# A change to a kernel

A Trainium2 kernel in raw Bass. Each change is traced through the code before it is run; then its result is given, and at the end why.

## The inputs

From the reference program:

~~~python
D_MODEL = 1024
BATCH = 1
SEQ = 256
DEPTH = 2
N_MIXERS = 2
N_HEADS = 8
HEAD_DIM = D_MODEL // N_HEADS
ATTN_WIDTH = N_HEADS * HEAD_DIM
BLOCK = 256
TOPK_BLOCKS = 3
QUERY_CHUNK = 32
CONV_WIDTH = 3
D_FF = int(math.ceil((8 * D_MODEL / 3) / 256) * 256)
N_ATTN_LAYERS = (DEPTH + 1) // 2
N_CONV_LAYERS = DEPTH // 2
EPS = 1e-6
N_A_LAYERS = DEPTH // 2
N_B_LAYERS = DEPTH - N_A_LAYERS
MIX_W = D_MODEL
MEM_LEN = 256
MEM_HEADS = 4
MEM_HEAD_DIM = 64
MEM_W = MEM_HEADS * MEM_HEAD_DIM
SEQ_MIX_W = MIX_W - MEM_W
HGRN_EXPAND = 128
HGRN_HEADS = SEQ_MIX_W // HGRN_EXPAND
HGRN_DK = HGRN_EXPAND
HGRN_DV = SEQ_MIX_W // HGRN_HEADS
HGRN_CHUNK = 64
SB_HEAD_DIM = 64
SB_HEADS = SEQ_MIX_W // SB_HEAD_DIM
SB_BLOCK = 128
A_IN_W = 4 * SEQ_MIX_W + MEM_W
B_IN_W = SEQ_MIX_W + MEM_W
N_GROUPS = 4
EXPERTS_PER_GROUP = 4
N_EXPERTS = N_GROUPS * EXPERTS_PER_GROUP
TOP_K_IN_GROUP = 2
D_EXPERT = 256
DEEPNORM_ALPHA = (2 * DEPTH) ** 0.25
DEEPNORM_BETA = (8 * DEPTH) ** -0.25
def setup_inputs(seed=0):
    out = dict(first_inputs(seed))
    for name, value in second_inputs(seed + 1).items():
        if name != "x":
            out[name + "_2"] = value
    return out
def setup_inputs(seed=0):
    import zlib
    import numpy as np
    out = dict(_drawn_inputs(seed))
    spreads = {}
    factors = {'norm_mix': 3.464,
     'norm_ffn': 4.515,
     'q_gain': 8.0,
     'k_gain': 8.0,
     'mem_2': 3.461,
     'a_gnorm_2': 8.0,
     'w_mem_kv_2': 2.999,
     'b_group_2': 8.0,
     'b_router_2': 8.0}
    for name, (base, spread) in spreads.items():
        noise = np.random.default_rng([zlib.crc32(name.encode()), seed]).standard_normal(out[name].shape)
        drawn = base * np.exp(spread * noise) if base else spread * noise
        out[name] = __import__('jax').numpy.asarray(drawn.astype(out[name].dtype))
    for name, factor in factors.items():
        out[name] = (out[name] * factor).astype(out[name].dtype)
    return out
~~~

## The kernel

This version passes the check below. Parts that the changes do not touch are left out, as marked.

~~~python
import math
from contextlib import ExitStack, contextmanager
import concourse.bass as bass
from concourse import mybir
F32 = mybir.dt.float32
F32R = mybir.dt.float32r
U8 = mybir.dt.uint8
I32 = mybir.dt.int32
ALU = mybir.AluOpType
ACT = mybir.ActivationFunctionType
AX = mybir.AxisListType
P = 128
S = 256
TT = S // P
D = 1024
KT = D // P
NC = 512
UK = 4
# ... lines 19 to 26 left out
GRP = 4
OVER = GRP - 1
NTILE = NEXP + OVER
# ... lines 30 to 38 left out
        self.sem, self.n, self.per, self.it = sem, 0, 0, None
    def value(self, ahead=0):
        return self.n + ahead if self.it is None else self.it * self.per + (self.n + ahead)
    def up(self, by=1):
        self.n += by
        return self.value()
# ... lines 45 to 73 left out
def build(nc, A, out):
    ctx = ExitStack()
    with ctx:
        def sb(name, shape, dt=F32):
            return ctx.enter_context(nc.sbuf_tensor(name, shape, dt))
        def sem(name):
            return ctx.enter_context(nc.semaphore(name))
# ... lines 81 to 86 left out
        FT = sb("features", [P, 20, S])
# ... lines 88 to 93 left out
        W = sb("scratch", [P, 41 * 256])
# ... lines 95 to 97 left out
        Z = sb("small", [P, 8 * 256])
        ah = sb("act_high", [P, 2, S], F32R)
        al = sb("act_low", [P, 2, S], F32R)
        ident = sb("ident", [P, P])
        ones = sb("ones", [P, P])
# ... lines 103 to 106 left out
        scol = sb("silu_c", [P, 8])
# ... lines 108 to 117 left out
        cring = W[:, 0:16 * 256].rearrange("p (s k n) -> p s k n", s=2, k=UK)
        accw = W[:, 16 * 256:32 * 256].rearrange("p (c n) -> p c n", n=NC)
        gb = W[:, 32 * 256:40 * 256].rearrange("p (g n) -> p g n", g=2)
        pfx = W[:, 0:6 * 256].rearrange("p (h t) -> p h t", h=HG)
        sfx = W[:, 6 * 256:12 * 256].rearrange("p (h t) -> p h t", h=HG)
        qd = W[:, 12 * 256:18 * 256].rearrange("p (h t) -> p h t", h=HG)
        kd = W[:, 18 * 256:24 * 256].rearrange("p (h t) -> p h t", h=HG)
        scD = W[:, 24 * 256:30 * 256].rearrange("p (h t) -> p h t", h=HG)
        scX = W[:, 30 * 256:33 * 256].rearrange("p (h t) -> p h t", h=HG)
        nstrict = W[:, 24 * 256:24 * 256 + 384]
        nones = W[:, 26 * 256:26 * 256 + P]
        mk = W[:, 33 * 256:37 * 256].rearrange("p (l b m) -> p l b m", l=2, b=2)
        mv = W[:, 37 * 256:41 * 256].rearrange("p (l t n) -> p l t n", l=2, t=2)
        lnv = W[:, 0:8 * 256].rearrange("p (g n) -> p g n", g=2)
        mstrict = W[:, 8 * 256:8 * 256 + 384]
        rw = W[:, 10 * 256:10 * 256 + 160].rearrange("p (k n) -> p k n", k=KT)
        rbias = W[:, 11 * 256:11 * 256 + 20]
        rt = W[:, 12 * 256:20 * 256]
# ... lines 136 to 144 left out
        rw_both = rt[:, 512:832].rearrange("p (k n) -> p k n", k=KT)
        rw_gained, rw_shifted = rw_both[:, :, 0:20], rw_both[:, :, 20:40]
        chosen_by = rt[:, 408:448].rearrange("p (t c) -> p t c", t=TT)
        uses, group_hot = chosen_by[:, :, 0:NEXP], chosen_by[:, :, NEXP:NEXP + GRP]
        least = rt[:, 2004:2020]
        in_windows = FT[:, :, :].rearrange("p (w a) t -> p w (a t)", a=4).rearrange("p w (k s) -> p w k s", s=P)
        ps = ctx.enter_context(nc.psum_tensor("ps", [P, 8, 512], F32))
        raw_loaded = [sem(f"raw_loaded{i}") for i in range(RAW)]
        cols_loaded = sem("cols_loaded")
# ... lines 154 to 160 stand in the diff
        mem_turned = sem("mem_turned")
        mem_high = sem("mem_high")
        mem_low = sem("mem_low")
        mem_stored = sem("mem_stored")
        mem_back = sem("mem_back")
        h_split = sem("h_split")
        l_split = sem("l_split")
        unit_used = sem("unit_used")
        act_step = sem("act_step")
        dve_step = sem("dve_step")
# ... lines 171 to 176 stand in the diff
        stat_ready = sem("stat_ready")
        x0_ready = sem("x0_ready")
        row0_ready = sem("row0_ready")
        xn_ready = sem("xn_ready")
        xt_ready = sem("xt_ready")
        v_ready = sem("v_ready")
# ... lines 183 to 249 left out
        scores_cleared = sem("scores_cleared")
        late_taken = sem("late_taken")
        row1_ready = sem("row1_ready")
        x0_summed = sem("x0_summed")
        x1_summed = sem("x1_summed")
# ... lines 255 to 266 stand in the diff
        def mod(which):
            return modA[:, 8 * which:8 * which + 8], modB[:, 8 * which:8 * which + 8]
        def shifted_parts(g):
            return Z[:, 512 * g:512 * g + 512].rearrange("p (k t) -> p k t", k=2)
        def ln_cols(kind, layer):
            o = C_LN + 32 * kind + 8 * layer
# ... lines 273 to 275 left out
        spare = FT[:, 16:20, :].rearrange("p k t -> p (k t)")
        def moba_wave(w):
            heads = []
            for h in (2 * w, 2 * w + 1):
                q, k, v = FT[:, h, :], FT[:, 8 + h, :], tv[:, :, h * P:(h + 1) * P]
                heads.append(dict(
                    scores=((0, P, q[:, 0:P], k[:, 0:P]), (P, 3 * P, q[:, P:S], k[:, 0:S])),
                    masked=(0, 2 * P), outs=((0, S, v[:, 0, :], 0), (P, S, v[:, 1, :], 2 * P))))
            return dict(heads=heads, w=3 * P, spans=((0, P), (P, 3 * P)), turns=((0, 0), (P, P), (2 * P, 2 * P)),
                        blk=2 * w, nb=2, rows=P, turned=[two_rows(x) for x in (W[:, 20 * 256:24 * 256], W[:, 16 * 256:20 * 256], spare, W[:, 20 * 256:24 * 256])],
                        prob=[two_rows(spare), tv[:, :, NC:2 * NC], two_rows(Z[:, 0:1024]), two_rows(Z[:, 1024:2048])][w])
        def mem_wave(l, w):
            heads = []
            for a in range(2):
                r = slice(64 * a, 64 * a + 64)
                q, k = FT[r, 18 + w, :], mk[r, l, w, :]
                v = mv[:, l, :, 128 * w + 64 * a:128 * w + 64 * a + 64]
                heads.append(dict(
                    scores=((0, S, q[:, 0:P], k), (S, 2 * S, q[:, P:S], k)), masked=(),
                    outs=((0, S, v[:, 0, :], 0), (0, S, v[:, 1, :], 2 * P))))
            places = [W[:, o * 256:o * 256 + 1024].rearrange("p (a c) -> p a c", a=2) for o in (16, 20)] if l else \
                [FT[:, 12:16, :].rearrange("p (a k) t -> p a (k t)", a=2), tv[:, :, 0:NC]]
            return dict(heads=heads, w=4 * P, spans=((0, S), (S, 2 * S)),
# ... lines 299 to 316 left out
        def sb_buf(w):
            x = FT[:, :, :].rearrange("p k t -> p (k t)")[:, 3072 + (w % 4) * 768:] if w % 4 < 2 else Z[:, (w % 4 - 2) * 1024:]
# ... lines 319 to 332 left out
        def block_decay(m):
# ... lines 334 to 336 left out
            return W[:, o:o + 1536 // m].rearrange("p (h b) -> p h b", h=HG)
# ... lines 338 to 344 left out
            return slice(3 * u, 3 * u + 3)
        def gather_bank(k):
            return ps[:, 4 + k // 2, (k % 2) * S:(k % 2 + 1) * S]
        def level_bank(l, u):
            return 4 + 2 * u
        @block.sync
# ... lines 351 to 371 stand in the diff
                u = n[0] + j
                slot = u % RAW
                if u >= RAW or hsp.it is not None:
                    sp.wait_ge(h_split, hsp.up())
                    sp.wait_ge(l_split, lsp.up())
                sp.dma_start(dst_a(raw[slot]), src_a).then_inc(raw_loaded[slot], 16)
                sp.dma_start(dst_b(raw[slot]), src_b).then_inc(raw_loaded[slot], 16)
# ... lines 379 to 384 left out
            def two_columns(wa, c0, wb, c1):
                va, vb = (w.rearrange("(k p) n -> p k n", p=P) for w in (wa, wb))
# ... lines 387 to 398 left out
            def ffn(chunks, gu, dn):
                gu(0, 0)
                n[0] += 2
                loops, rest = divmod(chunks - 1, 2)
                with looped(sp, loops, {hsp: 6, lsp: 6}) as it:
# ... lines 404 to 417 left out
            def moe(layer):
# ... lines 419 to 438 left out
                sp.wait_ge(over_ready, layer + 1)
# ... lines 440 to 451 left out
            for c in (0, 2, 1, 3, 4, 5):
                columns(A["w_qkv"][0], c * NC, NC)
                if c == 1:
                    for dst, src in ((ntri[:, :], A["k_ntri"]), (mcausal[:, :], A["k_causal"]),
                                     (levels_in, A["k_levels"])):
                        sp.dma_start(dst, src).then_inc(masks_loaded, 16)
# ... lines 458 to 468 left out
            sp.wait_ge(mem_low, 4)
            for kept, part in zip(mem_kept, (mem_h, mem_l)):
                sp.dma_start(kept, part[:, :, :].bitcast(F32)).then_inc(mem_stored, 16)
            for c0, c1 in ((4 * MIX, MIX), (MIX + FW, None), (0, None), (NC, 2 * MIX + NC), (2 * MIX, None), (3 * MIX, None)):
                if c1 is None:
                    columns(A["a_w_in_2"][0], c0, NC)
                else:
                    two_columns(A["a_w_in_2"][0], c0, A["a_w_in_2"][0], c1)
            columns(A["a_w_in_2"][0], 3 * MIX + NC, FW)
            for c in range(2):
                columns(A["w_o_2"][0], c * NC, NC)
            moe(0)
            columns(A["w_mem_kv_2"][1], 0, NC)
            w_kv, w_q = A["w_kv_shared_2"], A["b_w_in_2"][0]
            two_columns(w_q, MIX, w_kv, NC)
            columns(w_kv, 0, NC)
            columns(w_q, 0, NC)
            two_columns(w_q, NC, w_kv, MIX + NC)
            columns(w_kv, MIX, NC)
            for c in range(2):
                columns(A["w_o_2"][1], c * NC, NC)
# ... lines 490 to 492 left out
            for t in range(TT):
                sp.wait_ge(x_ready, xrd.up())
                sp.dma_start(out.rearrange("b (t p) d -> p (b t) d", p=P)[:, t, :], xs[:, t, :]).then_inc(out_done, 16)
            sp.wait_ge(out_done, 32)
        @block.gpsimd
        def _(pool):
            used = Count(ada_used)
            def ada(layer, c0, c1):
                v = A["w_ada"][layer].rearrange("(k p) n -> p k n", p=P)
                def chunk(c):
                    for q in range(2):
                        pool.wait_ge(ada_used, used.up())
                        pool.dma_start(cring[:, q, :, :], v[:, q * UK:(q + 1) * UK, bass.ds(c * NC, NC)]) \
# ... lines 506 to 511 stand in the diff
                    c0 = 5
                with looped(pool, c1 - c0, {used: 2}) as it:
                    chunk(it + c0)
            def gate_rows(layer):
                for g, c0 in enumerate((2 * D, 5 * D)):
                    pool.dma_start(gb[:, g, :], A["b_ada"][layer:layer + 1, c0:c0 + D].to_broadcast([P, D])) \
# ... lines 518 to 529 left out
            def ln_rows(kind, layer):
                pool.dma_start(lnv[:, 0, :], A[f"ln_{kind}_g_2"][layer:layer + 1, :].to_broadcast([P, D])) \
                    .then_inc(row_loaded, 16)
                pool.dma_start(lnv[:, 1, :], A[f"ln_{kind}_b_2"][layer:layer + 1, :].to_broadcast([P, D])) \
                    .then_inc(row_loaded, 16)
            def router_rows(layer):
# ... lines 536 to 539 left out
                pool.dma_start(rbias[:, 0:4], A["b_group_2"][layer:layer + 1, :].to_broadcast([P, 4])) \
                    .then_inc(row_loaded, 16)
                pool.dma_start(rbias[:, 4:20], A["b_router_2"][layer:layer + 1, :].to_broadcast([P, 16])) \
# ... lines 543 to 549 left out
            def apply_rows(turns):
                pool.wait_ge(x_ready, xrd.up())
                pool.wait_ge(xt_ready, 4 * turns - 4)
                first = {7: 1, 9: GRP + 1}
                pool.wait_ge(row_loaded, ROWS[turns])
                for t in range(TT):
                    if turns != 8:
                        pool.wait_ge(scattered, first[turns] + 2 * t)
# ... lines 558 to 563 left out
                    elif turns != 8:
                        pool.wait_ge(scattered, first[turns] + 1)
                    else:
                        pool.wait_ge(unit_used, PLAN["kv"] + 3 + 4 * t)
                    pool.tensor_tensor(xs[:, t, :], xs[:, t, :], lnv[:, 1, :], ALU.add).then_inc(ln_applied if t else pool_step, 1)
# ... lines 569 to 582 left out
        def _(act):
# ... lines 584 to 696 left out
                act.activation(xs[:, 1, :], xs[:, 1, :], ACT.Identity, bias=st[:, 7:8], scale=st[:, 5:6]).then_inc(x_ready, 1)
                act.wait_ge(x_ready, xrd.up())
            act.wait_ge(cols_loaded, 16)
            scr = Count(sc_ready)
            act.activation(scol[:, :], cols[:, C_C:C_C + 8], ACT.Exp, scale=-1.0).then_inc(sc_ready, 1)
            scr.up()
# ... lines 703 to 708 stand in the diff
            lin = [0]
            flip = [0]
            def pair(b=0, e=2):
                o = 2 * ((lin[0] + flip[0]) % 2)
                return ps[:, o + b:o + e, :]
# ... lines 714 to 717 left out
            sq, rs = Z[:, 0:1024], Z[:, 1024:2048]
# ... lines 719 to 755 left out
            def values_out(c):
                act.activation(tv[:, :, c * NC:(c + 1) * NC], pair(), ACT.Copy).then_inc(lin_evac, 1)
# ... lines 758 to 815 left out
            def ffn(ph, chunks, with_mem=False):
                def silu():
                    act.wait_ge(unit_used, used.up())
                    act.activation(Z[:, 0:512].rearrange("p (t n) -> p t n", t=2), ps[:, 0:2, 0:FW], ACT.Silu).then_inc(sil_ready, 1)
# ... lines 820 to 858 left out
            def gated_high(g):
                act.activation(hh[:, 4 * g:4 * g + 4, :], Z[:, 1024 * g:1024 * g + 1024].rearrange("p (k t) -> p k t", k=4), ACT.Copy).then_inc(hh_ready, 1)
# ... lines 861 to 897 left out
            def features(b0, nb, func, last=True, skip=0, scale=1.0):
                src = pair().rearrange("p a (b t) -> p (a b) t", t=S)[:, skip:skip + nb, :]
                act.activation(FT[:, b0:b0 + nb, :], src, func, scale=scale).then_inc(lin_evac if last else act_step, 1)
# ... lines 901 to 945 left out
            act.activation(FT[:, 6:12, :], sfx, ACT.Exp, bias=st[:, 64:65], scale=-1.0).then_inc(exp_ready, 1)
# ... lines 947 to 952 left out
            act.activation(W[:, 18 * 256:18 * 256 + 1512], W[:, 18 * 256:18 * 256 + 1512], ACT.Exp).then_inc(exp_ready, 1)
# ... lines 954 to 984 left out
            act.activation(hh[:, HG:HG + 2, :], FT[:, 18:20, :], ACT.Copy).then_inc(hh_ready, 1)
# ... lines 986 to 1029 left out
            def moe(ph, scale, shift):
# ... lines 1031 to 1057 left out
                def silu():
                    act.wait_ge(unit_used, used.up())
                    act.activation(Z[:, 0:FW], ps[:, 0, 0:FW], ACT.Silu).then_inc(sil_ready, 1)
# ... lines 1061 to 1187 left out
            for i in range(2, SBH // 2 + 3):
# ... lines 1189 to 1196 left out
                if i == 5:
                    act.activation(hh[:, HG:HG + 2, :], FT[:, 18:20, :], ACT.Copy).then_inc(hh_ready, 1)
# ... lines 1199 to 1209 left out
        def _(dve):
# ... lines 1211 to 1230 left out
            accd, usedd = Count(ada_acc), Count(ada_used)
# ... lines 1232 to 1260 left out
            dve.wait_ge(dve_step, step.up())
            dve.wait_ge(sc_ready, 1)
            dve.tensor_scalar(scol[:, :], scol[:, :], 1.0, None, ALU.add).then_inc(dve_step, 1)
            dve.wait_ge(dve_step, step.up())
            dve.reciprocal(scol[:, :], scol[:, :]).then_inc(dve_step, 1)
# ... lines 1266 to 1271 stand in the diff
                    dve.wait_ge(ada_loaded[q], 16 * (g - 3) if it is None else it * 32 + 16 * (g - 3))
                    for k in range(UK):
                        w, s = cring[:, q, k, :], scol[:, UK * q + k:UK * q + k + 1]
                        if q == k == 0:
                            i = dve.tensor_scalar(acc, w, s, None, ALU.mult)
                        else:
                            i = dve.scalar_tensor_tensor(acc, w, s, acc, ALU.mult, ALU.add)
                        i.then_inc(ada_used if k == UK - 1 else ada_acc, 1)
                        dve.wait_ge(ada_used if k == UK - 1 else ada_acc, (usedd if k == UK - 1 else accd).up())
            ft_acc = FT[:, :, :].rearrange("p (c a) t -> p c (a t)", a=2)
            def acc_of(layer, c):
                if layer == 0:
                    return ft_acc[:, c % 10, :] if c < 4 or c >= 10 else layer0_acc(c)
                return ft_acc[:, c + 2, :] if c < 8 else accw[:, c - 4, :]
            msum, mtk = Count(mod_sums), Count(mod_taken)
            def mod_cols(layer, which, bank):
                dve.wait_ge(mod_sums, msum.up())
# ... lines 1289 to 1292 left out
                dve.tensor_tensor(modB[:, o], m[:, 0:8], b[:, 0:8], ALU.add).then_inc(dve_step, 1)
                dve.wait_ge(dve_step, step.up())
                dve.tensor_tensor(modA[:, o], m[:, 8:16], b[:, 8:16], ALU.add).then_inc(dve_step, 1)
                dve.wait_ge(dve_step, step.up())
                dve.scalar_tensor_tensor(modA[:, o], modA[:, o], 1.0, gain, ALU.add, ALU.mult).then_inc(mod_taken, 1)
                dve.wait_ge(mod_taken, mtk.up())
            def mod_gate(g, bank):
                dve.wait_ge(mod_sums, msum.up())
                dve.tensor_tensor(gb[:, g, :], ps[:, bank:bank + 2, :].rearrange("p a b -> p (a b)"), gb[:, g, :], ALU.add).then_inc(mod_taken, 1)
# ... lines 1302 to 1327 left out
            def transposed_mod(scale, shift):
                for g in range(2):
                    dve.wait_ge(xt_ready, xt.up())
                    xt.up()
                    for q in range(2):
                        k = 2 * g + q
                        i = dve.tensor_scalar(Z[:, k * S:(k + 1) * S], ps[:, 4 + g, q * S:(q + 1) * S],
                                              scale[:, k:k + 1], shift[:, k:k + 1], ALU.mult, ALU.add)
# ... lines 1336 to 1340 left out
                    dve.tensor_tensor(hl[:, 2 * g:2 * g + 2, :], shifted_parts(g), hh[:, 2 * g:2 * g + 2, :].bitcast(F32),
                                      ALU.subtract).then_inc(h_ready, 1)
                    hr.up()
                for g in (2, 3):
                    low(g)
            def transposed_plain(bank=4):
# ... lines 1347 to 1368 stand in the diff
            ahead(0)
            rsr, nrm = Count(rs_ready), Count(normed)
            def qk_norm(c):
                dve.wait_ge(rs_ready, rsr.up())
                b = 4 * (0, 2, 1, 3)[c]
                f = FT[:, b:b + 4, :].rearrange("p k t -> p (k t)")
                gain = cols[:, C_KG:C_KG + 1] if c % 2 else st[:, 62:63]
                dve.scalar_tensor_tensor(f, f, gain, Z[:, 1024:2048], ALU.mult, ALU.mult).then_inc(normed, 1)
# ... lines 1377 to 1392 left out
            def probs(waves, w):
# ... lines 1394 to 1397 left out
                for t, (c0, c1) in enumerate(m["spans"]):
                    z = m["prob"][:, :, c0:c1]
                    r = st[:, 24 + 4 * b + t:28 + 4 * b:2].unsqueeze(2).to_broadcast([P, 2, c1 - c0])
# ... lines 1401 to 1452 left out
            def add_gated(g, after):
                for a in range(2):
                    for t in range(TT):
# ... lines 1456 to 1465 left out
                        dve.tensor_tensor(xs[:, t, c], xs[:, t, c], tv[:, t, c], ALU.add).then_inc(x_ready if last else x0_ready, 1)
# ... lines 1467 to 1478 left out
            def ffn(ph, chunks, weight, extra=None, first_extra=None, tail=None):
                def product(c, r=0):
                    dve.wait_ge(sil_ready, silr.up())
                    for t in range(TT):
                        sil = Z[:, t * FW:(t + 1) * FW]
                        up = ps[:, t, FW:2 * FW]
                        dve.scalar_tensor_tensor(
                            Z[:, 512 + t * FW:512 + (t + 1) * FW], sil, weight(t, c), up, ALU.mult, ALU.mult).then_inc(act_ready, 1)
# ... lines 1487 to 1544 left out
            for c in range(6):
# ... lines 1546 to 1557 left out
                if c in (2, 3):
                    f = cu[:, 4 * (c - 2):4 * (c - 1), :].rearrange("p k t -> p (k t)")
                    dve.tensor_tensor(f, f, Z[:, 1024 * (c % 2):1024 * (c % 2) + 1024], ALU.mult).then_inc(lin_taken, 1)
                    dve.wait_ge(lin_taken, ptk.up())
                    for k in range(4 * (c - 2), 4 * (c - 1)):
# ... lines 1563 to 1565 left out
                        dve.scalar_tensor_tensor(cy[:, k, 1:S], cu[:, k, 0:S - 1], w(1), cy[:, k, 1:S], ALU.mult, ALU.add).then_inc(dve_step, 1)
                        dve.wait_ge(dve_step, step.up())
                        dve.scalar_tensor_tensor(cy[:, k, 2:S], cu[:, k, 0:S - 2], w(0), cy[:, k, 2:S], ALU.mult, ALU.add).then_inc(dve_step, 1)
# ... lines 1569 to 1602 left out
            dve.scalar_tensor_tensor(sfx, f, 0.0, kd, ALU.max, ALU.add).then_inc(qk_in, 1)
            dve.wait_ge(qk_in, dkr.up())
            ahead(PLAN["a_in"] + 5)
            for m in (1, 2, 4, 8, 16, 32):
                pairs = block_decay(m).rearrange("p h (b c) -> p h b c", c=2)
                dve.tensor_tensor(block_decay(2 * m), pairs[:, :, :, 0], pairs[:, :, :, 1],
                                  ALU.add).then_inc(sums_ready if m == 32 else dve_step, 1)
# ... lines 1610 to 1632 left out
            for l in range(8):
                m = 2 ** max(l - 1, 0)
                for u in range(2):
                    hs = half_heads(u)
                    dve.wait_ge(lev_scores, levs.up())
                    if l:
                        qb, ka, nb = halves(qd[:, hs, :], m)[:, :, 1, :], halves(kk[:, hs, :], m)[:, :, 0, :], 3 * S // (2 * m)
                        dve.tensor_tensor(qb, qb, pair_decay(m, hs, 0).to_broadcast([P, nb, m]), ALU.mult).then_inc(dve_step, 1)
                        dve.wait_ge(dve_step, step.up())
                        dve.tensor_tensor(ka, ka, pair_decay(m, hs, 1).to_broadcast([P, nb, m]), ALU.mult).then_inc(dk_ready, 1)
# ... lines 1643 to 1649 left out
            dve.tensor_tensor(hl[:, HG:HG + 2, :], FT[:, 18:20, :], hh[:, HG:HG + 2, :].bitcast(F32), ALU.subtract).then_inc(ol_ready, 1)
# ... lines 1651 to 1677 left out
            def router_gain(layer):
# ... lines 1679 to 1684 left out
                if layer == 0:
                    dve.wait_ge(small_loaded, 32)
                    dve.scalar_tensor_tensor(slot_tri[:, :], ident[:, :], SLOT0, mstrict[:, 0:P], ALU.mult, ALU.add).then_inc(dve_step, 1)
                    step.up()
                    dve.tensor_tensor(join[:, :], ident[0:40, 0:20], ident[0:40, 20:40], ALU.add).then_inc(dve_step, 1)
# ... lines 1690 to 1694 left out
            def post_norm(after, last=False):
# ... lines 1696 to 1698 left out
                def quarter(t, a):
# ... lines 1700 to 1710 left out
                    dve.scalar_tensor_tensor(x, x, ALPHA, ps[:, 4 + 2 * t + a, :], ALU.mult, ALU.add).then_inc(done, 1)
                    dve.wait_ge(done, count.up())
                def quarter_stats(t, a):
                    o = 32 + 12 * t + 6 * a
                    dve.bn_stats(st[:, o:o + 6], xs[:, t, a * NC:(a + 1) * NC]).then_inc(dve_step, 1)
# ... lines 1716 to 1726 left out
                def router_terms():
                    base = rt[:, 928:948]
                    dve.wait_ge(router_shift, rsum.value(1))
                    dve.tensor_tensor(base, ps[:, 6, 20:40], rbias, ALU.add).then_inc(dve_step, 1)
# ... lines 1731 to 1754 left out
                if last:
                    dve.wait_ge(row_loaded, 368)
                    for t in range(TT):
# ... lines 1758 to 1763 left out
                        dve.scalar_tensor_tensor(x, x, st[:, 4 + t:5 + t], lnv[:, 1, :], ALU.mult, ALU.add).then_inc(x_ready, 1)
# ... lines 1765 to 1787 left out
            def sort_in():
# ... lines 1789 to 1791 left out
                for t in range(TT):
                    dve.scalar_tensor_tensor(lg[:, 20 * t:20 * t + 20], ps[:, 3, 20 * t:20 * t + 20], st[:, 4 + t:5 + t],
                                             rt[:, 960 + 20 * t:980 + 20 * t], ALU.mult, ALU.add).then_inc(dve_step, 1)
# ... lines 1795 to 1806 left out
                dve.tensor_tensor(g3(ex), g3(lg), mx.unsqueeze(2).to_broadcast([P, 10, 4]), ALU.subtract).then_inc(router_ready, 1)
# ... lines 1808 to 1818 left out
                dve.scalar_tensor_tensor(g3(negs), g3(sums[:, 2, 0:NEXP]), -4.0, group_ids[:, 24:28].unsqueeze(1).to_broadcast([P, GRP, 4]),
                                         ALU.mult, ALU.add).then_inc(dve_step, 1)
# ... lines 1821 to 1823 left out
                dve.tensor_tensor(g3(least), g3(negs), tops.unsqueeze(2).to_broadcast([P, GRP, 4]), ALU.is_equal).then_inc(dve_step, 1)
                done()
                dve.tensor_tensor(in_least, sums[:, :, 0:NEXP], least.unsqueeze(1).to_broadcast([P, 3, NEXP]), ALU.mult).then_inc(dve_step, 1)
                done()
                dve.tensor_reduce(of_least, in_least.rearrange("p r (g e) -> p r g e", e=4), AX.X, ALU.add).then_inc(dve_step, 1)
# ... lines 1829 to 1831 left out
                dve.tensor_tensor(others, others, of_least[:, TT:TT + 1, :].to_broadcast([P, TT, GRP]), ALU.add).then_inc(dve_step, 1)
# ... lines 1833 to 1835 left out
                def select(w0):
                    for t in range(TT):
                        dve.tensor_tensor(sel_r[t][:, w0 * P:(w0 + 2) * P].rearrange("p (w s) -> p w s", w=2),
                                          slots.unsqueeze(1).to_broadcast([P, 2, P]),
                                          place[:, t, w0:w0 + 2].unsqueeze(2).to_broadcast([P, 2, P]), ALU.is_equal).then_inc(sel_ready, 1)
# ... lines 1841 to 1848 left out
            def over_selection():
# ... lines 1850 to 1852 left out
                dve.tensor_scalar(over, over, -float(P), None, ALU.add).then_inc(dve_step, 1)
# ... lines 1854 to 1857 left out
            def over_start():
                many, base, last, at = rt[:, 352:356], rt[:, 360:361], rt[:, 361:362], rt[:, 468:484]
                behind, three, four = rt[:, 364:367], rt[:, 368:371], rt[:, 372:376]
                dve.tensor_reduce(many, g3(negs), AX.X, ALU.add).then_inc(dve_step, 1)
# ... lines 1862 to 1866 left out
                dve.tensor_tensor(g3(at), g3(at), many.unsqueeze(2).to_broadcast([P, GRP, 4]), ALU.mult).then_inc(dve_step, 1)
# ... lines 1868 to 1874 left out
                dve.tensor_scalar(three, group_ids[:, 28:28 + OVER], base, None, ALU.add).then_inc(dve_step, 1)
# ... lines 1876 to 1878 left out
                dve.tensor_tensor(three, three, behind, ALU.add).then_inc(dve_step, 1)
# ... lines 1880 to 1888 left out
                dve.tensor_tensor(gate, three, four[:, 0:3], ALU.add).then_inc(dve_step, 1)
# ... lines 1890 to 1893 left out
            def best_two():
# ... lines 1895 to 1899 left out
                dve.tensor_reduce(g3(beaten), pairs.rearrange("p g j i -> p g i j"), AX.X, ALU.add).then_inc(dve_step, 1)
                done()
                dve.tensor_reduce(g3(beats), pairs, AX.X, ALU.add).then_inc(dve_step, 1)
# ... lines 1903 to 1905 left out
                dve.tensor_tensor(g3(best), g3(beats), group_ids[:, 24:28].unsqueeze(1).to_broadcast([P, 10, 4]), ALU.is_gt).then_inc(dve_step, 1)
                done()
            def gates():
                sums = rt[:, 256:266]
                dve.wait_ge(exp_ready, exr.up())
                dve.tensor_reduce(sums, g3(ex), AX.X, ALU.add).then_inc(dve_step, 1)
# ... lines 1912 to 1914 left out
                dve.tensor_reduce(mx, g3(best), AX.X, ALU.add).then_inc(dve_step, 1)
# ... lines 1916 to 1921 left out
                dve.tensor_tensor(share, group_hot, by_tile(sums)[:, :, 0:1].to_broadcast([P, TT, GRP]), ALU.mult).then_inc(dve_step, 1)
# ... lines 1923 to 1925 left out
                for t in range(TT):
                    dve.tensor_tensor(g3(gate[:, t, :]), g3(best[:, 20 * t + 4:20 * t + 20]),
                                      share[:, t, :].unsqueeze(2).to_broadcast([P, 4, 4]), ALU.mult).then_inc(gates_ready if t else dve_step, 1)
                    dve.wait_ge(gates_ready if t else dve_step, (gtr if t else step).up())
            def gates_in():
# ... lines 1931 to 1933 left out
                dve.tensor_reduce(rt[:, 372:376], ps[:, 3, 128:128 + NEXP].rearrange("p (g e) -> p e g", e=4), AX.X, ALU.add).then_inc(dve_step, 1)
# ... lines 1935 to 2007 left out
            def sb_soft(w):
# ... lines 2009 to 2011 left out
                dve.scalar_tensor_tensor(nb, sb_scores(w), 0.0, nb, ALU.max, ALU.add).then_inc(dve_step, 1)
# ... lines 2013 to 2016 left out
            def sb_logs(w):
                dve.wait_ge(rest_ready, rr.up())
                dve.scalar_tensor_tensor(sb_buf(w), sb_scores(w), 0.0, nstrict.unsqueeze(1).to_broadcast([P, 2, 384]),
                                         ALU.min, ALU.add).then_inc(la_ready, 1)
# ... lines 2021 to 2033 left out
            for i in range(2, SBH // 2 + 3):
# ... lines 2035 to 2040 left out
                if i == 6:
                    dve.wait_ge(hh_ready, hhr.up())
                    dve.tensor_tensor(hl[:, HG:HG + 2, :], FT[:, 18:20, :], hh[:, HG:HG + 2, :].bitcast(F32), ALU.subtract).then_inc(ol_ready, 1)
# ... lines 2044 to 2049 left out
        def _(pe):
# ... lines 2051 to 2118 left out
            def turn_halves(fill):
                for t in range(TT):
                    pe.wait_ge(xn_ready, xn.up())
                    for g in (0, 2, 1, 3):
                        for k in range(2):
                            c = (2 * g + k) * P
                            i = pe.transpose(ps[:, 4 + g, k * S + t * P:k * S + (t + 1) * P], tv[:, t, c:c + P], ident[:, :])
# ... lines 2126 to 2128 left out
                    if t == 0:
                        keep_busy(fill, 0)
            usedd, msum, mtk = Count(ada_used), Count(mod_sums), Count(mod_taken)
            ft_acc = FT[:, :, :].rearrange("p (c a) t -> p c (a t)", a=2)
            def keep_busy(count, bank):
                for _ in range(count):
                    pe.matmul(ps[:, bank, 0:P], ones[:, :], ident[:, :], start=True, stop=True)
            def acc_of(layer, c):
                if layer == 0:
                    return ft_acc[:, c % 10, :] if c < 4 or c >= 10 else layer0_acc(c)
                return ft_acc[:, c + 2, :] if c < 8 else accw[:, c - 4, :]
            def mod_cols(layer, which, bank, cs=range(4)):
                for c in cs:
                    for q in range(4):
                        width = P if bank == 3 else 1
                        i = pe.matmul(ps[:, bank, 4 * c + q:4 * c + q + width], acc_of(layer, 6 * which + c)[:, q * P:(q + 1) * P],
                                      ones[:, 0:width], start=True, stop=True)
                if c == 3:
                    i.then_inc(mod_sums, 1)
                    msum.up()
            def mod_gate(layer, g, bank):
                for c in range(2):
# ... lines 2151 to 2183 stand in the diff
            sqs, rsr = Count(sq_sum), Count(rs_ready)
            def square_sums():
                for a in range(2):
                    i = pe.matmul(ps[:, 4 + a, :], ones[:, :], Z[:, a * 512:(a + 1) * 512], start=True, stop=True)
                i.then_inc(sq_sum, 1)
                sqs.up()
# ... lines 2190 to 2192 left out
            def scores(waves, banks, w):
                for a, m in enumerate(waves[w]["heads"]):
                    bank = score_banks(w, banks)[:, a, :]
                    for c0, c1, x, y in m["scores"]:
                        i = pe.matmul(bank[:, c0:c1], x, y, start=True, stop=not m["masked"], skip_group_check=True)
                        if m["masked"]:
                            i = pe.matmul(bank[:, c1 - P:c1], ident[:, :], mcausal[:, :], start=False, stop=True,
                                          skip_group_check=True)
                i.then_inc(s_ready, 1)
                sr.up()
            def mem_scores(l, evacuated):
                pe.wait_ge(lin_evac, evacuated)
                for w in range(2):
                    for a, m in enumerate(MEM[l][w]["heads"]):
                        for c0, c1, x, y in m["scores"]:
                            i = pe.matmul(ps[:, 4 + 2 * w + a, c0:c1], x, y, start=True, stop=True, skip_group_check=True)
# ... lines 2209 to 2211 left out
            def mem_turns(l, w):
                pe.wait_ge(p_ready, pr.up())
                for a in range(2):
                    for x, y in MEM[l][w]["turns"]:
                        i = pe.transpose(ps[:, 4 + 2 * w + a, y:y + P], MEM[l][w]["prob"][:, a, x:x + P], ident[:, :])
# ... lines 2217 to 2313 left out
            pe.wait_ge(ada_used, usedd.up(4))
# ... lines 2315 to 2329 left out
            pe.wait_ge(ada_used, usedd.up(8))
# ... lines 2331 to 2417 left out
            def ffn_gate(layer):
                pe.wait_ge(ada_used, usedd.up(4))
                mod_gate(layer, 1, 0)
            ffn("ffn0", NFF, before_last=lambda: ffn_gate(0))
            pe.wait_ge(ada_used, usedd.up(8))
# ... lines 2423 to 2426 left out
            for c in range(6):
                if c == 1:
                    pe.wait_ge(ada_used, usedd.up(4))
                    mod_gate(1, 0, 4)
                if c == 2:
                    pe.wait_ge(ada_used, usedd.up(4))
                elif c == 3:
                    pe.wait_ge(ada_used, usedd.up(4))
# ... lines 2435 to 2447 left out
            def mem_block(q, b, pair):
# ... lines 2449 to 2451 left out
                for k in range(UK):
                    m_h, m_l, w_h, w_l = mem_h[:, UK * q + k, :], mem_l[:, UK * q + k, :], wh[u][:, k, :], wl[u][:, k, :]
                    first, last = q == k == 0 and b % 2 == 0, q == 1 and k == UK - 1
# ... lines 2455 to 2590 left out
            def router():
# ... lines 2592 to 2603 left out
                for t in range(TT):
                    i = pe.matmul(ps[:, 3, 20 * t:20 * t + 20], router_out[:, t * P:(t + 1) * P], join[:, :], start=True, stop=True,
                                  skip_group_check=True)
# ... lines 2607 to 2612 left out
            def moe():
# ... lines 2614 to 2644 left out
                def other_windows():
                    pe.wait_ge(gather_taken, gtk.up(KT - 2))
# ... lines 2647 to 2667 left out
                def sel_turn():
                    pe.wait_ge(gather_taken, gtk.up(KT))
# ... lines 2670 to 2703 left out
                def down(c):
                    first, last = c % GRP == 0, c % GRP == GRP - 1 or c == NTILE - 1
# ... lines 2706 to 2784 left out
            def sb_outs(w):
# ... lines 2786 to 2788 left out
                for a in range(2):
# ... lines 2790 to 2792 left out
                    j = pe.matmul(o[:, P:S], tv[:, 1, 64 * h:64 * h + 64], nb[:, S:S + P], start=False, stop=True,
                                  skip_group_check=True)
# ... lines 2795 to 2862 left out
~~~

## The check

Each version is built for the chip and then run in the instruction-level simulator with its race detector on. The run must end, and the outputs must be finite and agree with the reference within bounds. A version can fail by a data race, a semaphore race, a deadlock, NaN or inf, wrong values, a read of memory that it has not written, or a refusal by the build. The simulator fills memory that was never written with NaN and refuses most reads of bytes that still belong to an earlier tile. The race detector takes semaphore waits and drains, with what follows from them, as order. Queue order serves between TensorE's matmuls and transposes, except in the row-tile case below; on another engine it does not order a compute instruction's write after an earlier compute instruction's read, whatever the distance. It also counts as data races, when nothing orders them, two engines on one PSUM bank and 32-partition quadrant, reads included; two matmuls from different row tiles of one tiling mode into one bank and quadrant; and two Pool instructions in which different Q7 cores both read or both write the same 16 partitions, the cores being counted from each operand's start partition. A wait on an engine's compute instruction covers its earlier compute instructions. Most reads of SBUF or PSUM bytes last written under another tensor's name are refused, padding included.

## Change 1, to the kernel above

~~~diff
--- before.py
+++ after.py
@@ -154,7 +154,7 @@
         small_loaded = sem("small_loaded")
         masks_loaded = sem("masks_loaded")
         x_loaded = sem("x_loaded")
-        ada_first = [sem(f"ada_first{i}") for i in range(6)]
+        ada_first = [sem(f"ada_first{i}") for i in range(KT)]
         ada_loaded = [sem(f"ada_loaded{i}") for i in range(2)]
         row_loaded = sem("row_loaded")
         mem_loaded = sem("mem_loaded")
@@ -171,6 +171,8 @@
         ada_used = sem("ada_used")
         ada_acc = sem("ada_acc")
         sc_ready = sem("sc_ready")
+        wide_ready = sem("wide_ready")
+        mod_rows_ready = sem("mod_rows_ready")
         mod_sums = sem("mod_sums")
         mod_taken = sem("mod_taken")
         root_ready = sem("root_ready")
@@ -255,12 +257,11 @@
         mem_kept = [nc.dram_tensor(f"mem_kept_{name}", [P, KT, S], F32, kind="Internal").ap() for name in ("high", "low")]
         block = ctx.enter_context(nc.Block())
         used_until = PLAN["end"]
-        first_halves = [cring[:, 0, :, :], cring[:, 1, :, :],
-                        W[:, 16 * 256:24 * 256].rearrange("p (k n) -> p k n", k=UK),
-                        W[:, 24 * 256:32 * 256].rearrange("p (k n) -> p k n", k=UK),
-                        Z[:, :].rearrange("p (k n) -> p k n", k=UK),
-                        FT[:, 8:16, :].rearrange("p (k a) t -> p k (a t)", k=UK),
-                        cring[:, 0, :, :], cring[:, 1, :, :]]
+        first_rows = [cring[:, 0, :, :].rearrange("p k n -> p (k n)"), cring[:, 1, :, :].rearrange("p k n -> p (k n)"),
+                      W[:, 16 * 256:24 * 256], W[:, 24 * 256:32 * 256], Z[:, :], FT[:, 8:16, :].rearrange("p k t -> p (k t)"),
+                      FT[:, 0:8, :].rearrange("p k t -> p (k t)"), cring[:, 1, :, :].rearrange("p k n -> p (k n)")]
+        silu_wide = W[:, 32 * 256:33 * 256].rearrange("p (k m) -> p k m", k=KT)
+        mod_rows = FT[:, 0:2, :].rearrange("p a t -> p (a t)")
         levels_in = FT[:, 16:20, :].rearrange("p a t -> p (a t)")
         def layer0_acc(c):
             return accw[:, c - 4 if c < 6 else c - 2, :]
@@ -351,21 +352,18 @@
         def _(sp):
             xr = A["x"].rearrange("b (t p) d -> p (b t) d", p=P)
             wa = A["w_ada"][0].rearrange("(k p) n -> p k n", p=P)
-            def first_ada(h):
-                c, q = divmod(h, 2)
-                sp.dma_start(first_halves[h], wa[:, q * UK:(q + 1) * UK, c * NC:(c + 1) * NC]) \
-                    .then_inc(ada_first[h % 6], 16)
+            def first_ada(k):
+                sp.dma_start(first_rows[k], wa[:, k, 0:4 * NC]).then_inc(ada_first[k], 16)
             sp.dma_start(cols[:, :], A["cols"]).then_inc(cols_loaded, 16)
             first_ada(0)
             first_ada(1)
             sp.dma_start(xs[:, :, :], xr).then_inc(x_loaded, 16)
             for dst, src in ((ident[:, :], A["k_ident"]), (ones[:, :], A["k_ones"])):
                 sp.dma_start(dst, src).then_inc(small_loaded, 16)
-            for h in range(2, 6):
-                first_ada(h)
-            for h in range(6, 8):
-                sp.wait_ge(ada_used, h - 5)
-                first_ada(h)
+            for k in range(2, 7):
+                first_ada(k)
+            sp.wait_ge(ada_used, 1)
+            first_ada(7)
             hsp, lsp = Count(h_split), Count(l_split)
             n = [0]
             def load(src_a, src_b, dst_a, dst_b, j=0):
@@ -506,6 +504,7 @@
                             .then_inc(ada_loaded[q], 16)
                 if layer == c0 == 0:
                     used.n = 5
+                    pool.wait_ge(ada_used, 7)
                     chunk(4)
                     pool.wait_ge(unit_used, PLAN["qkv"] + 1)
                     gate_rows(0)
@@ -703,6 +702,8 @@
             act.wait_ge(x_loaded, 16)
             act.wait_ge(dve_step, 2)
             rms_stats(True)
+            act.wait_ge(ada_used, 7)
+            act.activation(mod_rows, ps[:, 2, :], ACT.Copy).then_inc(mod_rows_ready, 1)
             ahead(-2)
             transposed_mod(*mod(0), 1)
             ahead(0)
@@ -1266,6 +1267,7 @@
             dve.wait_ge(dve_step, step.up())
             dve.tensor_tensor(scol[:, :], scol[:, :], cols[:, C_C:C_C + 8], ALU.mult).then_inc(dve_step, 1)
             dve.wait_ge(dve_step, step.up())
+            dve.tensor_copy(silu_wide, scol[:, :].unsqueeze(2).to_broadcast([P, KT, 32])).then_inc(wide_ready, 1)
             def ada(layer, c, acc, it=None, parts=(0, 1)):
                 g = 12 * layer + c
                 for q in parts:
@@ -1347,22 +1349,8 @@
                 for g in range(4):
                     low(g, bank)
                 xt.n += 4
-            def first_ada(h):
-                acc = acc_of(0, h // 2)
-                dve.wait_ge(ada_first[h % 6], 32 if h >= 6 else 16)
-                for k in range(UK):
-                    w, s = first_halves[h][:, k, :], scol[:, UK * (h % 2) + k:UK * (h % 2) + k + 1]
-                    if k == 0 and h in (0, 2, 4, 6):
-                        i = dve.tensor_scalar(acc, w, s, None, ALU.mult)
-                    else:
-                        i = dve.scalar_tensor_tensor(acc, w, s, acc, ALU.mult, ALU.add)
-                    i.then_inc(ada_used if k == UK - 1 else ada_acc, 1)
-                    dve.wait_ge(ada_used if k == UK - 1 else ada_acc, (usedd if k == UK - 1 else accd).up())
-            for h in (0, 1, 2):
-                first_ada(h)
+            usedd.up(7)
             rms_apply()
-            for h in (4, 5, 6, 7):
-                first_ada(h)
             ahead(-2)
             mod_cols(0, 0, 3)
             transposed_mod(*mod(0))
@@ -2151,33 +2139,29 @@
                     i = pe.matmul(ps[:, bank + c, :], ones[:, :], acc_of(layer, 6 * g + 4 + c), start=True, stop=True)
                 i.then_inc(mod_sums, 1)
                 msum.up()
-            def first_cols(c, q, first):
-                return ps[:, 3, 4 * c + q:4 * c + q + 1], dict(start=first, stop=False, skip_group_check=True)
-            def first_sums(c):
-                for q in range(4):
-                    o, flags = first_cols(c, q, c == q == 0)
-                    i = pe.matmul(o, acc_of(0, c)[:, q * P:(q + 1) * P], ones[:, 0:1], **flags)
-                return i
-            def first_direct(c):
-                h = 2 * c + 1
-                pe.wait_ge(ada_first[h % 6], 32 if h >= 6 else 16)
-                for q in range(4):
-                    for k in range(UK):
-                        o, flags = first_cols(c, q, False)
-                        i = pe.matmul(o, first_halves[h][:, k, q * P:(q + 1) * P], scol[:, UK + k:UK + k + 1], **flags)
-                return i
+            def first_products(k):
+                pe.wait_ge(ada_first[k], 16)
+                for c in range(4):
+                    i = pe.matmul(ps[32 * c:32 * c + 32, 2, :], silu_wide[:, k, :], first_rows[k][:, c * NC:(c + 1) * NC],
+                                  start=k == 0, stop=k == KT - 1, skip_group_check=True)
+                if k:
+                    i.then_inc(ada_used, 1)
+                    usedd.up()
             pe.wait_ge(small_loaded, 32)
-            pe.wait_ge(ada_used, usedd.up(2))
-            first_sums(0)
-            first_direct(1)
-            pe.wait_ge(ada_used, usedd.up())
-            first_sums(1)
+            pe.wait_ge(wide_ready, 1)
+            for k in range(4):
+                first_products(k)
+                keep_busy(4, 0)
             pe.wait_ge(xn_ready, xn.up())
             transposes(tv)
-            pe.wait_ge(ada_used, usedd.up(2))
-            first_sums(2)
-            pe.wait_ge(ada_used, usedd.up(2))
-            first_sums(3).then_inc(mod_sums, 1)
+            for k in range(4, KT):
+                first_products(k)
+                keep_busy(3, 0)
+            pe.wait_ge(mod_rows_ready, 1)
+            for q in range(4):
+                i = pe.matmul(ps[:, 3, 0:16].rearrange("p (c q) -> p q c", q=4)[:, q, :], mod_rows[:, q * P:(q + 1) * P], ident[:, 0:P:32],
+                              start=q == 0, stop=q == 3, skip_group_check=True)
+            i.then_inc(mod_sums, 1)
             msum.up()
             keep_busy(10, 0)
             pe.wait_ge(mod_taken, mtk.up())
~~~

### Trace

1. Hunks in order.
 - `ada_first` grows from 6 to KT = 8 semaphores; `wide_ready` and `mod_rows_ready` are new.
 - `first_halves` becomes `first_rows`, eight [128, 2048] views of `cring`, `W`, `Z` and `FT`. New views: `silu_wide` = W 32*256..33*256 and `mod_rows` = FT blocks 0:2.
 - SP loads one row block k per DMA, with a wait only before k = 7.
 - Pool waits `ada_used` 7 before `chunk(4)`.
 - ACT copies PSUM bank 2 to `mod_rows` after `rms_stats`.
 - DVE writes `silu_wide`, loses `first_ada` and counts `usedd.up(7)`.
 - PE does column-tiled products into bank 2, then four selecting matmuls into bank 3, with `keep_busy` on bank 0.

2. Shapes. `cring[:, 0, :, :]` is [P, 4, 512], flattened to 2048. W 16..24 and 24..32 blocks are 2048 each, `Z` is 8*256 = 2048, and each FT slice of 8 blocks is 2048. The source `wa[:, k, 0:4 * NC]` is [128, 2048]. `silu_wide` is 8*32 = 256 floats, exactly one block. All views agree, and no SBUF is added. Four semaphores are added. The complete list is left out, but the visible region of declarations is about a hundred lines, so no shortage is shown.

3. Do the products compute the same sums? For k, `silu_wide[:, k, :]` is `scol[:, k]` repeated 32 times, K = 128 and M = 32. The moving operand is `first_rows[k][:, c * NC:(c + 1) * NC]`, N = 512 fp32, one bank. Output `ps[32 * c:32 * c + 32, 2, :]` receives in every one of its 32 rows sum over k, p of scol[p, k] * w_ada[k*128+p, c*512+n]. The old code paired `scol[:, UK * q + k]` with row block q*UK + k, so the k numbering matches.

4. Flags in bank 2. At k = 0 each c has `start=True`. The Trainium skill's PSUM page limits that clear to the bank and the quadrants written, so c = 1 at partitions 32..63 leaves c = 0's quadrant alone. Trips k = 1..7 then accumulate in each quadrant. Could interleaved `keep_busy` disturb this? It writes `ps[:, bank, 0:P]` with bank 0, another bank. All four products use the whole 128 rows, so they differ in column tile only. The skill's TensorE page names output start partitions 0/32/64/96 as legal column tiles, and tiles in different columns may share a bank in disjoint partitions. No bank conflict follows.

5. `ada_used` counts. PE increments on the c = 3 matmul for k = 1..7, values 1..7. The old DVE calls were h = 0, 1, 2 and 4..7, also seven. DVE's `usedd.up(7)` and PE's seven `up()` calls both end at 7, and `pe.wait_ge(ada_used, usedd.up(4))` later means 11 as before. Pool has `used.n = 5`, so `chunk(4)` waits 6 and 7, already covered by the new wait for 7.

6. Two engines now increment `ada_used`. Can a DVE increment meet a PE wait target? DVE's next increment is in `ada(0, 4)`, after `ada_loaded[q]` at 16*(4-3) = 16. That DMA comes from `chunk(4)`, after `pool.wait_ge(ada_used, 7)`. Thus DVE's increment 8 follows PE's seventh. Without the new Pool wait, slot 0 could have been loaded at 6; the line `pool.wait_ge(ada_used, 7)` shuts that.

7. Reuse of `cring` slot 1. k = 1 and k = 7 share it. SP's `wait_ge(ada_used, 1)` needs k = 1's c = 3 matmul, and TensorE completes matmuls in order, so all four reads are over. k = 7 has its own `ada_first[7]`, so 16 is the correct target. k = 0 in slot 0 is not reloaded until `chunk(4)`, after 7.

8. Other overlaps. `ada(0, 4)` writes `layer0_acc(4)` = `accw[:, 0, :]`, W 16..18, which k = 2 read; the chain of step 6 orders it. `Z` holds k = 4 and is overwritten by `transposed_mod`. DVE reaches it after `mod_cols`, which waits `mod_sums`, posted after all products; ACT reaches it after its own wait for 7. `silu_wide` lies in `gb[:, 0, :]`, written by `gate_rows(0)` only after Pool's `unit_used` wait, and before that by `ada_used` 7. FT 0:8 holds k = 6, and ACT writes `mod_rows` there only after 7.

9. Does `rms_stats(True)` use any of these places? Its body is left out. `Z`, FT 0:16 and W 0..32 were already live as weights or accumulators around it. Bank 2 and W block 32 are the newly claimed ones, and nothing printed touches them that early.

10. `silu_wide` as a write. DVE waits `dve_step` after the final multiply into `scol`, then copies with `then_inc(wide_ready, 1)`; PE waits `wide_ready` 1 before k = 0. It does not raise `dve_step`, so `step` keeps its count. `scol` is not rewritten in printed code.

11. ACT copy. `act.wait_ge(ada_used, 7)` covers all writes to bank 2, all 128 partitions and 512 columns are written, and the result is [128, 512] into FT 0:2. Meanwhile PE runs only `keep_busy(3, 0)` in bank 0, then waits `mod_rows_ready`. Bank 2's next PE use comes after that wait. Closed.

12. Selecting matmuls. For q, lhsT is `mod_rows[:, q * P:(q + 1) * P]`, [128, 128], and rhs is `ident[:, 0:P:32]`, [128, 4], one in rows 0, 32, 64, 96. Output column index is 4c + q, stride 4. Partition m gets `mod_rows[32c, q*128 + m]`, which is ada column c*512 + q*128 + m. The old `first_cols` used `4 * c + q` with the same meaning. q = 0 clears the bank's bits and writes columns 0, 4, 8, 12; q = 1..3 find their own columns clear and overwrite. The skill says a strided output sets bits only on the columns addressed. `mod_sums` rises on q = 3, once, as `msum.up()` expects.

13. Deadlock walk. PE k = 0..3 need early DMAs and `wide_ready`, which needs `cols` and ACT's Exp. Then PE waits `xn_ready`: DVE's `rms_apply` needs ACT's `rms_stats`, which precedes ACT's wait for 7. PE then does k = 4..7, with k = 7 loaded after value 1. ACT copies, and PE finishes. DVE's `ahead(-2)` may wait on ACT, but ACT waits on PE, which needs only `xn_ready`, already posted. No cycle.

14. DVE's removed waits. `ada_acc` loses its first 21 increments and `accd` loses the same 21, so they still agree. The removed waits on `ada_first` guarded reads that are gone.

15. Weighing. No fault was found in the printed lines. The riskiest access is ACT writing `mod_rows` over k = 6's weights, closed by `act.wait_ge(ada_used, 7)`; next is the shared `ada_used`, closed by Pool's wait for 7. Remaining doubt lies in the unseen `rms_stats` scratch and builder acceptance of the fourth column tile. The forecast is a pass.

Verdict before the run: it passes the check (chance of passing: 83 in 100).

### Result

The version passed the check.

## Why change 1 passed

A near version failed with a data race:

~~~text
PsumBankConflict: PSUM bank conflict (core 0): Activation READ(ps) and the earlier DVE READ(ps) both use PSUM bank 2, partitions 0-31, and nothing orders them: the earlier instruction is DVE instruction #51 and engine Activation is only synchronized with DVE instructions through #50.
Prior Instruction I-3005 : DVE TensorCopy wait:S[ada_used]>=7 out=[dt.float32@features_set+256:[[5120, 128], [1, 256]]] in=[dt.float32@ps_set+1280:[[4096, 128], [1, 256]]]  update:S[mod_rows_high]++1
[cut]
~~~

From that version to this one (the hunks that bear on the fault; 3 others are left out):

~~~diff
--- before.py
+++ after.py
@@ -173,6 +173,5 @@
         sc_ready = sem("sc_ready")
         wide_ready = sem("wide_ready")
-        mod_rows_low = sem("mod_rows_low")
-        mod_rows_high = sem("mod_rows_high")
+        mod_rows_ready = sem("mod_rows_ready")
         mod_sums = sem("mod_sums")
         mod_taken = sem("mod_taken")
@@ -705,5 +704,5 @@
             rms_stats(True)
             act.wait_ge(ada_used, 7)
-            act.activation(mod_rows[:, 0:256], ps[:, 2, 0:256], ACT.Copy).then_inc(mod_rows_low, 1)
+            act.activation(mod_rows, ps[:, 2, :], ACT.Copy).then_inc(mod_rows_ready, 1)
             ahead(-2)
             transposed_mod(*mod(0), 1)
@@ -1353,6 +1352,4 @@
             usedd.up(7)
             rms_apply()
-            dve.wait_ge(ada_used, 7)
-            dve.tensor_copy(mod_rows[:, 256:512], ps[:, 2, 256:512]).then_inc(mod_rows_high, 1)
             ahead(-2)
             mod_cols(0, 0, 3)
@@ -2161,9 +2158,6 @@
                 first_products(k)
                 keep_busy(3, 0)
+            pe.wait_ge(mod_rows_ready, 1)
             for q in range(4):
-                if q == 0:
-                    pe.wait_ge(mod_rows_low, 1)
-                if q == 2:
-                    pe.wait_ge(mod_rows_high, 1)
                 i = pe.matmul(ps[:, 3, 0:16].rearrange("p (c q) -> p q c", q=4)[:, q, :], mod_rows[:, q * P:(q + 1) * P], ident[:, 0:P:32],
                               start=q == 0, stop=q == 3, skip_group_check=True)
~~~

Bank 2 is where this could most easily break. It holds the four product rows until they are copied to SBUF. In the passing version one engine does the whole copy after every product: `act.wait_ge(ada_used, 7)`, then `act.activation(mod_rows, ps[:, 2, :], ACT.Copy)`. PE's seventh increment sits on the c = 3 matmul of k = 7, and until `mod_rows_ready` PE issues only `keep_busy(3, 0)` into bank 0.

The near version split the copy: ACT took `ps[:, 2, 0:256]` and DVE took `ps[:, 2, 256:512]`, both released by `ada_used` 7, neither waiting for the other. The message prints the DVE half: `ps_set+1280` is 2 * 512 + 256. The Activation read is cut off; it is likely the ACT half. The columns are disjoint, but the check counts two engines in one bank and 32-partition quadrant, reads included. The PSUM page agrees: on trn2 a ScalarE read with a VectorE read of one bank and quadrant raised `PSUM_COLLISION`, disjoint columns too.

The selecting matmuls wait `mod_rows_ready` 1, and DVE first reads the result from bank 3 after `mod_sums`. Giving each row block its own `ada_first[k]` is a separate change that the message does not concern.

The trace in hindsight. Step 11 decided it for PE against ACT: the copy waits for 7 while PE stays in bank 0. It did not ask whether DVE also reads bank 2, which is the near version's fault; step 9 only says nothing printed touches bank 2 that early. The counts hold on recounting: seven `ada_used` increments, and 7 calls of 3 giving 21 lost `ada_acc` increments. Step 9 rested on the left-out body of `rms_stats`, step 13 partly on the left-out `ahead`; the pass settles both for the simulator, along with the doubt over accepting the fourth column tile.

To carry over. When a PSUM result is copied out, check that no second engine reads the same bank and 32-partition quadrant without an ordering wait, even in disjoint columns; splitting one copy within a bank and quadrant between ACT and DVE on the same semaphore value breaks this.
